# A change to a kernel

A Trainium2 kernel in raw Bass. Each change is traced through the code before it is run; then its result is given, and at the end why.

## The inputs

From the reference program:

~~~python
D_MODEL = 1024
BATCH = 1
SEQ = 512
DEPTH = 2
GRID_W = 64
MIX_WIDTH = 2 * D_MODEL
FOURIER_WIDTH = MIX_WIDTH // 2
N_FOURIER_GROUPS = 4
FOURIER_GROUP = FOURIER_WIDTH // N_FOURIER_GROUPS
ATTN_WIDTH = MIX_WIDTH - FOURIER_WIDTH
HEAD_DIM = 128
N_Q_HEADS = ATTN_WIDTH // HEAD_DIM
N_KV_HEADS = 2
Q_PER_KV = N_Q_HEADS // N_KV_HEADS
KV_WIDTH = N_KV_HEADS * HEAD_DIM
Q_BLOCK = 128
ROPE_THETA = 10000.0
ROPE_AXIS_DIM = HEAD_DIM // 2
RNN_WIDTH = MIX_WIDTH
N_RNN_BLOCKS = 16
RNN_BLOCK = RNN_WIDTH // N_RNN_BLOCKS
CONV_WIDTH = 4
CONV_LEFT = 2
RG_LRU_C = 8.0
NORM_EPS = 1e-6
EVEN_IN_WIDTH = 2 * FOURIER_WIDTH + ATTN_WIDTH + 2 * KV_WIDTH + ATTN_WIDTH
EVEN_SPLITS = (FOURIER_WIDTH,
               2 * FOURIER_WIDTH,
               2 * FOURIER_WIDTH + ATTN_WIDTH,
               2 * FOURIER_WIDTH + ATTN_WIDTH + KV_WIDTH,
               2 * FOURIER_WIDTH + ATTN_WIDTH + 2 * KV_WIDTH)
DEPTH_2 = 1
CHUNK = 64
EPS = 1e-6
GDN_HEADS = 8
GDN_DK = 128
def setup_inputs(seed=0):
    out = dict(first_inputs(seed))
    for name, value in second_inputs(seed + 1).items():
        if name != "x":
            out[name + "_2"] = value
    return out
def setup_inputs(seed=0):
    import zlib
    import numpy as np
    out = dict(_drawn_inputs(seed))
    spreads = {}
    factors = {'q_gain': 8.0,
     'k_gain': 4.675,
     'gate_a_b': 8.0,
     'gate_x_b': 5.785,
     'gdn_out_norm_w_2': 3.96,
     'hgrn_out_norm_w_2': 2.722,
     'norm_xattn_w_2': 5.196,
     'norm_mem_w_2': 5.15,
     'router_group_b_2': 64.0,
     'router_expert_b_2': 30.743,
     'final_norm_w_2': 7.628,
     'norm_ffn_w_2': 8.0}
    for name, (base, spread) in spreads.items():
        noise = np.random.default_rng([zlib.crc32(name.encode()), seed]).standard_normal(out[name].shape)
        drawn = base * np.exp(spread * noise) if base else spread * noise
        out[name] = jnp.asarray(drawn.astype(out[name].dtype))
    for name, factor in factors.items():
        out[name] = (out[name] * factor).astype(out[name].dtype)
    return out
~~~

## The kernel

This version passes the check below. Parts that the changes do not touch are left out, as marked.

~~~python
from contextlib import ExitStack
import numpy as np
import concourse.bass as bass
from concourse import mybir
F32 = mybir.dt.float32
F32R = mybir.dt.float32r
I32 = mybir.dt.int32
U32 = mybir.dt.uint32
ACT = mybir.ActivationFunctionType
ALU = mybir.AluOpType
AX = mybir.AxisListType
P = 128
SEQ = 512
NT = SEQ // P
D = 1024
KD = D // P
HD = 128
# ... lines 18 to 20 left out
NQ, NKV = 8, 2
RNN = 2048
RB = RNN // P
BATCH = 4
HEADS = 8
QC = 64
MEM = 256
XH, XD = 4, 256
# ... lines 29 to 31 left out
BLK = 64
NRB = SEQ // BLK
OVER = 2 * SEQ // BLK - 1
# ... lines 35 to 50 left out
    col = (s % grid_w).astype(np.float32)[:, None] * inv[None, :]
# ... lines 52 to 75 left out
def build(nc, io):
    ctx = ExitStack()
    sems = {}
    REUSED = {
# ... lines 80 to 88 left out
        "h_q": ("g_R4", 2 * HEADS),
# ... lines 90 to 96 stand in the diff
        "xa_sc": ("at_sc", NQ * NT),
        "xa_tr": ("at_tr", NQ * NT),
# ... lines 99 to 146 left out
    def after(name, n):
        return sem(name), (REUSED[name][1] + n if name in REUSED else n)
    def sem(name):
        if name in REUSED:
            name = REUSED[name][0]
        if name not in sems:
            sems[name] = ctx.enter_context(nc.semaphore(name))
        return sems[name]
# ... lines 155 to 169 left out
    def view(name, region, shape, dtype=F32, at=0):
        return nc.alloc_sbuf_tensor_at(name, shape, dtype, offset=regions + region * REG + at)
    masks = place("masks", [P, 13, P])
    ident, m_le, m_gt, m_addT, m_addS = (masks[:, k] for k in range(5))
# ... lines 174 to 184 left out
    psum = [ctx.enter_context(nc.psum_tensor(f"bank{b}", [P, 512], F32)) for b in range(8)]
# ... lines 186 to 190 left out
    units, panels = [], []
    split_of = []
    def unit(src, split=True):
# ... lines 194 to 201 left out
    def panel(srcs, evac, nj=4):
        us = [unit(s) for s in srcs]
        for u in us[:-1]:
            used_total[0] += 1
            u["free"] = ("unit_used", used_total[0])
        p = dict(units=[u["split"] for u in us], evac=evac, nj=nj, done=done_total[0], at=evac_total[evac])
        done_total[0] += nj
        evac_total[evac] += nj
        us[-1]["free"] = ("panel_done", done_total[0])
        panels.append(p)
        return len(panels) - 1
    def wcol(w, c0, k0=0, rows=D):
        return [w[k:k + 512, c0:c0 + 512].rearrange("(k p) n -> p k n", p=P) for k in range(k0, k0 + rows, 512)]
# ... lines 215 to 219 left out
    pn = {}
# ... lines 221 to 240 left out
    pn["i"] = [panel(wcol(w2, C2[3] + c), "A") for c in (0, 512)]
    pn["og_b"] = [panel(wcol(w2, C2[4] + c), "A") for c in (0, 512)]
# ... lines 243 to 251 stand in the diff
    xs = view("xs", 3, [P, NT, D])
# ... lines 253 to 278 left out
    qkvT = view("qkvT", 3, [P, 3 * HEADS, SEQ])
# ... lines 280 to 283 left out
    gs = [[view(f"gs{e}_{k}", 0, [P, 2, P], at=8192 * e + 1024 * k) for k in range(8)] for e in range(2)]
    nm16 = [view(f"nm16_{e}", 0, [P, 2, 2, P], at=8192 * e + 3072) for e in range(2)]
    nm2 = [view(f"nm2_{e}", 0, [P, 2, 2, P], at=8192 * e + 5120) for e in range(2)]
    u_tok = view("u_tok", 6, [P, NT, HEADS, P])
# ... lines 288 to 291 left out
    y_hi, y_lo = view("y_hi", 4, [P, KD, SEQ], F32R), view("y_lo", 5, [P, KD, SEQ], F32R)
# ... lines 293 to 299 stand in the diff
    hexp = view("hexp", 5, [P, HEADS, SEQ])
# ... lines 301 to 304 left out
    mem_tok, mem_xs = view("mem_tok", 5, [P, MEM // P, D]), view("mem_xs", 5, [P, MEM // P, D], at=8192)
    memT_hi, memT_lo = view("memT_hi", 6, [P, KD, MEM], F32R), view("memT_lo", 6, [P, KD, MEM], F32R, at=8192)
# ... lines 307 to 313 stand in the diff
    zeros = nc.alloc_sbuf_tensor_at("zeros", [P, P], F32, offset=rope_at + 3200)
# ... lines 315 to 358 left out
    y_rows = view("y_rows", 6, [BLK, D], at=4096)
    picked = [view(f"picked{t}", 1 + t // 2, [P, 2, D], at=8192 * (t % 2)) for t in range(NT)]
    last_gain = view("last_gain", 4, [P, D])
    G_EVEN, G_ODD, G_MIX, G_X, G_MEM, CONV_B, LB, LAM = 0, 8, 16, 24, 32, 40, 56, 72
    CONV_W, GATE_AB, GATE_XB, CONV2 = PAR1, PAR1 + 64, PAR1 + 96, PAR2
    SS, RS, DECAY, HALF, LBC, OML, ST, SUMS = 0, 4, 8, 40, 72, 80, 96, 136
    T0, T1, T2, T3 = 200, 232, 264, 296
    ABC, GG, BETA, NBETA, CUM, ECUM, EREST, SB, ELAST, L2, DEC8 = 328, 392, 424, 456, 488, 520, 552, 584, 616, 648, 712
    qk_gain = small[:, ABC:ABC + 2 * HD].rearrange("p (k d) -> p k d", d=HD)
    def col(c, n=1):
        return small[:, c:c + n]
    def pcol(c, n=1):
        return par[:, c:c + n]
    def f32(ap):
        return ap.bitcast(F32)
    class Chain:
# ... lines 375 to 379 left out
        def wait(self):
            self.eng.wait_ge(self.sem, self.n)
        def link(self, ins):
            self(ins)
            self.wait()
# ... lines 385 to 394 stand in the diff
    block = ctx.enter_context(nc.Block())
# ... lines 396 to 408 left out
                sp.dma_start(raw[s][:], u["src"]).then_inc(sem(f"raw_in{s}"), 16)
# ... lines 410 to 483 left out
        rows = OVER * BLK // 10
# ... lines 485 to 497 left out
        pool.wait_ge(sem("norm_rows"), rows_at["final"] + NT)
# ... lines 499 to 503 left out
                pool.wait_ge(sem("g_M"), 2 * (2 * h + e) + 2)
# ... lines 505 to 511 left out
                part(e, nm16[e][:, 0], 3).then_inc(sem("g_M128"), 1)
# ... lines 513 to 521 left out
        pool.wait_ge(sem("norm_rows"), rows_at["ffn"] + NT)
# ... lines 523 to 547 left out
            pool.wait_ge(sem("norm_rows"), rows_at["last"] + t + 1)
# ... lines 549 to 551 left out
    def _(pe):
        stage_n = [0]
        def stage(wait=True):
            stage_n[0] += 1
            if wait:
                together(pe, stage_n[0])
        def gemm(ps, act_in, feature, ntok=SEQ):
            for p in ps:
                pan = panels[p]
                if p >= 2:
                    old = panels[p - 2]
                    pe.wait_ge(sem("evac_act" if old["evac"] == "A" else "evac_dve"), old["at"] + old["nj"])
                for ui, m in enumerate(pan["units"]):
                    pe.wait_ge(sem("lo_done"), m + 1)
                    last_unit = ui == len(pan["units"]) - 1
                    wh, wl = w_hi[m % SPL], w_lo[m % SPL]
                    for j in range(pan["nj"]):
                        for k in range(4):
                            kk = 4 * ui + k
                            ah, al = act_in(kk)
                            first, last = kk == 0, last_unit and k == 3
                            if feature:
                                js = slice(j * P, j * P + P)
                                pairs = [(wh[:, k, js], ah), (wl[:, k, js], ah), (wh[:, k, js], al)]
                                out = psum[4 * (p % 2) + j][:, 0:ntok]
                            else:
                                js = slice(j * P, j * P + P)
                                pairs = [(ah[:, js], wh[:, k]), (ah[:, js], wl[:, k]), (al[:, js], wh[:, k])]
                                out = psum[4 * (p % 2) + j][:]
                            for x, (st, mv) in enumerate(pairs):
                                mm = pe.matmul(out, st, mv, start=first and x == 0, stop=last and x == 2)
                        if last_unit:
# ... lines 584 to 596 stand in the diff
        pe.wait_ge(sem("masks_in"), 32)
# ... lines 598 to 602 left out
        pe.wait_ge(sem("norm_lo"), feat_at["even"] + KD)
# ... lines 604 to 627 left out
        pe.wait_ge(sem("evac_act"), old["at"] + old["nj"])
# ... lines 629 to 637 left out
        stage(wait=False)
# ... lines 639 to 688 left out
        pe.wait_ge(sem("norm_lo"), feat_at["odd"] + KD)
# ... lines 690 to 703 left out
        stage(wait=False)
# ... lines 705 to 711 left out
        pe.wait_ge(sem("norm_lo"), feat_at["mix"] + KD)
        gemm(pn["qkv2"], hT, True)
        pe.wait_ge(sem("ab_lo"), 1)
        last = panels[pn["qkv2"][-1]]
        pe.wait_ge(sem("evac_dve"), last["at"] + last["nj"])
# ... lines 717 to 742 left out
        EE = (0, 1)
        def bank(e, b):
            return psum[4 * e + b]
        def two(e, b, at, f, inc=None):
            for c in range(2):
                mm = pe.matmul(bank(e, b)[:, at + c * P:at + c * P + P], *f(c), start=True, stop=True)
            if inc:
                mm.then_inc(sem(inc), 1)
        def two_T(e, b, at, f, inc=None):
            for c in range(2):
# ... lines 753 to 770 stand in the diff
            for e in EE:
# ... lines 772 to 786 left out
            for e in EE:
                pe.wait_ge(sem("g_8"), g(e) + 1)
# ... lines 789 to 795 stand in the diff
                    pe.wait_ge(sem(("g_R8", "g_J0", "g_J1")[lv]), g(e) + 1)
# ... lines 797 to 813 stand in the diff
# ... lines 814 to 833 left out
            if t < NT - 1:
                for h in range(HEADS):
                    mm = pe.matmul(psum[4 + h // 4][:, (h % 4) * P:(h % 4) * P + P], qkvT[:, 2 * HEADS + h, ts], vnew[:, h],
                                   start=True, stop=True)
# ... lines 838 to 857 stand in the diff
        gemm(pn["q"], hT, True)
        gemm(pn["i"], hT, False)
        last = panels[pn["i"][-1]]
        pe.wait_ge(sem("evac_act"), last["at"] + last["nj"])
        for h in range(HEADS):
            pe.wait_ge(*after("h_kd", h + 1))
            for t in range(NT):
                tr = pe.transpose(psum[h][:, t * P:t * P + P], forget[:, h, t * P:t * P + P], ident)
            tr.then_inc(sem("h_kdT"), 1)
# ... lines 867 to 873 left out
        for t in range(NT):
# ... lines 875 to 883 left out
            for h in range(HEADS):
# ... lines 885 to 895 left out
                if h % 4 == 3:
# ... lines 897 to 945 stand in the diff
# ... lines 946 to 949 left out
        for t in range(NT):
            pe.wait_ge(sem("norm_rows"), rows_at["ffn"] + t + 1)
            for f in range(KD):
                tr = pe.transpose(psum[f][:, t * P:t * P + P], xs[:, t, f * P:f * P + P], ident)
# ... lines 954 to 1041 left out
    def _(act):
        stage_n = [0]
        next_hi = [0]
        def stage(wait=True):
            stage_n[0] += 1
            act.activation(mark_a[0:1, 0:1], mark_a[0:1, 1:2], ACT.Copy).then_inc(sem("act_stage"), 1)
            if wait:
                together(act, stage_n[0])
# ... lines 1050 to 1058 left out
        def gemm(ps, evac, ahead=SPL):
            for x, p in enumerate(ps):
                m0 = panels[p]["units"][0]
                hi_to(m0 + 2)
                if x and evac:
                    read(ps[x - 1], x - 1, evac)
                hi_to(m0 + len(panels[p]["units"]))
            if ahead:
                hi_to(next_hi[0] + 1)
            if evac:
                read(ps[-1], len(ps) - 1, evac)
            hi_to(panels[ps[-1]]["units"][-1] + 1 + ahead)
        def read(p, x, evac):
            for j in range(panels[p]["nj"]):
                act.wait_ge(sem("panel_done"), panels[p]["done"] + j + 1)
                ins = evac(x, j, psum[4 * (p % 2) + j])
                if panels[p]["evac"] == "A":
# ... lines 1076 to 1091 stand in the diff
            act.activation(pcol(c, n), psum[k][:, 0:n], ACT.Copy).then_inc(sem("par_done"), 1)
        act.wait_ge(sem("lam_abs"), 1)
        act.activation(col(T1, 32), col(T0, 32), ACT.Exp, scale=-1.0).then_inc(sem("lam_exp"), 1)
# ... lines 1095 to 1122 left out
        stage(wait=False)
# ... lines 1124 to 1193 left out
        stage(wait=False)
# ... lines 1195 to 1197 left out
        act.wait_ge(sem("norm_rows"), rows_at["final"] + NT)
# ... lines 1199 to 1203 left out
            act.wait_ge(sem("evac_dve"), last["at"] + last["nj"])
# ... lines 1205 to 1224 left out
        act.activation(col(T1, 32), col(T1, 32), ACT.Exp, scale=-1.0).then_inc(sem("g_act"), 1)
# ... lines 1226 to 1228 left out
        act.activation(col(ECUM, 32), psum[0][:, 0:32], ACT.Exp).then_inc(sem("g_ecum"), 1)
        act.activation(col(EREST, 32), psum[1][:, 0:32], ACT.Exp).then_inc(sem("g_ecum"), 1)
        EE = (0, 1)
# ... lines 1232 to 1247 stand in the diff
            for e in EE:
# ... lines 1249 to 1251 left out
            for e in EE:
                act.wait_ge(sem("g_R4"), g(e) + 1)
                act.activation(nm2[e][:, 0], gbank(e, 3, 256), ACT.Copy).then_inc(sem("g_8"), 1)
            for lv in range(3):
# ... lines 1256 to 1265 stand in the diff
                act.wait_ge(*after("s_ope", 2 * t + hg + 1))
                act.activation(u_tok[:, t, 4 * hg:4 * hg + 4], psum[2 + hg][:].rearrange("p (h d) -> p h d", d=P),
                               ACT.Copy).then_inc(sem("s_o"), 1)
        def branch(b, w_panels):
            act.wait_ge(sem("o_var"), 1 + (1 if b == "b" else 0))
# ... lines 1271 to 1281 stand in the diff
        gemm(pn["f"], to(lambda x, j: forget[:, 4 * x + j], ACT.Sigmoid))
        gemm(pn["q"], to(lambda x, j: hqT[:, 4 * x + j], ACT.Copy, scale=HD ** -0.5))
# ... lines 1284 to 1292 left out
        for h in H8:
            act.wait_ge(*after("h_q", h + 1))
            act.activation(hexp[:, h], hcum[:, h], ACT.Exp, scale=-1.0).then_inc(sem("h_en"), 1)
        for h in H8:
# ... lines 1297 to 1303 stand in the diff
            for hg in range(2):
                act.wait_ge(*after("hs_ope", 2 * t + hg + 1))
                act.activation(hintra[:, t, 4 * hg:4 * hg + 4], psum[4 + 2 * (t % 2) + hg][:].rearrange("p (h d) -> p h d", d=P),
                               ACT.Copy).then_inc(sem("hs_o"), 1)
# ... lines 1308 to 1323 stand in the diff
            h, t = i // NT, i % NT
# ... lines 1325 to 1346 stand in the diff
        gemm(pn["xo"], None)
# ... lines 1348 to 1435 left out
    def _(dve):
        own = Chain(dve, "dve_own")
        stage_n = [0]
        next_lo = [0]
        def stage(wait=True):
            stage_n[0] += 1
            dve.memset(mark_d[0:1, 0:1], 0.0).then_inc(sem("dve_stage"), 1)
            if wait:
                together(dve, stage_n[0])
# ... lines 1445 to 1451 left out
        def gemm(ps, evac, ahead=SPL):
            for x, p in enumerate(ps):
                m0 = panels[p]["units"][0]
                lo_to(m0 + 2)
                if x and evac:
                    read(ps[x - 1], x - 1, evac)
                lo_to(m0 + len(panels[p]["units"]))
            if ahead:
                lo_to(next_lo[0] + 1)
            if evac:
                read(ps[-1], len(ps) - 1, evac)
            lo_to(panels[ps[-1]]["units"][-1] + 1 + ahead)
        def read(p, x, evac):
            for j in range(panels[p]["nj"]):
                dve.wait_ge(sem("panel_done"), panels[p]["done"] + j + 1)
                evac(x, j, psum[4 * (p % 2) + j]).then_inc(sem("evac_dve"), 1)
        def add_to(dst):
            def evac(x, j, bank):
# ... lines 1470 to 1476 stand in the diff
            dve.wait_ge(sem("norm_std"), norm_at[name] + 1)
            own.link(dve.reciprocal(col(RS, nt), col(RS, nt)))
            for t in range(nt):
                if gain is None:
                    ins = dve.tensor_scalar(out[:, t], src[:, t], col(RS + t), None, ALU.mult)
# ... lines 1482 to 1492 stand in the diff
            own.link(dve.tensor_tensor(e, e, tmp, ALU.mult))
# ... lines 1494 to 1537 left out
        last = panels[pn["qkv"][-1]]
        dve.wait_ge(sem("evac_act"), last["at"] + last["nj"])
# ... lines 1540 to 1635 left out
        stage(wait=False)
# ... lines 1637 to 1640 left out
        dve.wait_ge(sem("norm_rows"), rows_at["final"] + NT)
# ... lines 1642 to 1659 left out
        def th(c):
            return col(c, 32).rearrange("p (t h) -> p t h", h=HEADS)
# ... lines 1662 to 1683 left out
        EE = (0, 1)
        def gbank(e, b, at=0):
# ... lines 1686 to 1710 stand in the diff
                q = qkvT[:, h, cs(e)].rearrange("p (c j) -> p c j", j=P)
                dve.tensor_tensor(q, q, gs[e][0][:], ALU.mult).then_inc(sem("g_qdec"), 1)
# ... lines 1713 to 1723 left out
            grow("g_R4pe", 3, "g_R4")
# ... lines 1725 to 1737 stand in the diff
# ... lines 1738 to 1758 left out
        def branch(b, w_panels):
# ... lines 1760 to 1769 left out
            own.wait()
            for t in range(NT):
# ... lines 1772 to 1785 stand in the diff
                def evac(x, j, bank):
                    f = 4 * x + j
# ... lines 1788 to 1793 stand in the diff
# ... lines 1794 to 1797 left out
        last = panels[pn["q"][-1]]
        dve.wait_ge(sem("evac_act"), last["at"] + last["nj"])
# ... lines 1800 to 1809 left out
        for h in H8:
# ... lines 1811 to 1815 left out
            own.wait()
            dve.tensor_tensor(cum, col(T0 + 8 * h, 8).unsqueeze(2).to_broadcast([P, SEQ // QC, QC]), cum, ALU.subtract).then_inc(sem("h_d"), 1)
# ... lines 1818 to 1824 stand in the diff
                              m_hgrn.unsqueeze(1).to_broadcast([P, NT, P]), ALU.mult)
# ... lines 1826 to 1840 left out
# ... lines 1841 to 1877 stand in the diff
# ... lines 1878 to 1947 left out
        for dst, of in ((eid, iota[:, 0:NE]), (first, start[:])):
# ... lines 1949 to 2033 left out
    io = {name: nc.dram_tensor(name, a.shape, mybir.dt.from_np(a.dtype), kind="ExternalInput").ap()
          for name, a in arrays.items()}
# ... lines 2036 to 2039 left out
~~~

## The check

Each version is built for the chip and then run in the instruction-level simulator with its race detector on. The run must end, and the outputs must be finite and agree with the reference within bounds. A version can fail by a data race, a semaphore race, a deadlock, NaN or inf, wrong values, a read of memory that it has not written, or a refusal by the build. The simulator fills memory that was never written with NaN and refuses most reads of bytes that still belong to an earlier tile.

## Change 1, to the kernel above

~~~diff
--- before.py
+++ after.py
@@ -90,7 +90,6 @@
         "h_d": ("g_R8", 2 * HEADS),
         "h_kd": ("g_J0", 2 * HEADS),
         "hs_S": ("g_J1", 2 * HEADS),
-        "h_kdT": ("g_row", 2 * HEADS),
         "h_in": ("g_gram", 2 * HEADS),
         "hs_kv": ("g_qk", 2 * HEADS),
         "hs_ope": ("g_NT", 2 * HEADS),
@@ -243,9 +242,9 @@
     pn["gate_b"] = [panel(wcol(w2, C2[6] + c), "A") for c in (0, 512)]
     pn["br_b"] = [panel(wcol(io["w_branch_b_2"][0], c), "D") for c in (0, 512)]
     pn["mix_out"] = [panel(wcol(io["w_out_2"][0], c), "D") for c in (0, 512)]
-    pn["xq"] = [panel(wcol(io["xattn_wq_2"][0], c), "A") for c in (0, 512)]
     pn["xk"] = [panel(wcol(io["xattn_wkv_2"][0], c), "A") for c in (0, 512)]
     pn["xv"] = [panel(wcol(io["xattn_wkv_2"][0], D + c), "A", nj=MEM // P) for c in (0, 512)]
+    pn["xq"] = [panel(wcol(io["xattn_wq_2"][0], c), "A") for c in (0, 512)]
     pn["xo"] = [panel(wcol(io["xattn_wo_2"][0], c), "D") for c in (0, 512)]
     resid = view("resid", 0, [P, NT, D])
     hT_hi, hT_lo = view("hT_hi", 1, [P, KD, SEQ], F32R), view("hT_lo", 2, [P, KD, SEQ], F32R)
@@ -293,7 +292,7 @@
     osq = {"a": view("osq_a", 0, [P, HEADS, P]), "b": view("osq_b", 6, [P, HEADS, P])}
     merged = view("merged", 7, [P, KD, SEQ])
     gate_b = view("gate_b", 6, [P, KD, SEQ])
-    mg_hi, mg_lo = view("mg_hi", 3, [P, KD, SEQ], F32R), view("mg_lo", 4, [P, KD, SEQ], F32R)
+    mg_hi, mg_lo = view("mg_hi", 3, [P, KD, SEQ], F32R), view("mg_lo", 1, [P, KD, SEQ], F32R)
     forget = view("forget", 0, [P, HEADS, SEQ])
     hqT = view("hqT", 3, [P, HEADS, SEQ])
     hv = view("hv", 4, [P, NT, D])
@@ -307,7 +306,7 @@
     xqT, xkT = view("xqT", 3, [P, KD, SEQ]), view("xkT", 4, [P, KD, MEM])
     xv = view("xv", 4, [P, MEM // P, D], at=8192)
     xpT = [view(f"xpT{b}", 7, [P, MEM // P, SEQ], at=4096 * b) for b in range(2)]
-    xprobs = [view(f"xprobs{b}", 7, [P, MEM], at=8192 + 1024 * b) for b in range(2)]
+    xprobs = [view(f"xprobs{b}", 7, [P, MEM], at=8192 + 1024 * b) for b in range(4)]
     xo_hi, xo_lo = view("xo_hi", 5, [P, KD, SEQ], F32R), view("xo_lo", 6, [P, KD, SEQ], F32R)
     scan_mask = nc.alloc_sbuf_tensor_at("scan_mask", [P, SEQ], F32, offset=rope_at)
     out_norm = nc.alloc_sbuf_tensor_at("out_norm", [P, 2, HD], F32, offset=rope_at + 2048)
@@ -385,10 +384,12 @@
     unit_free = {u["split"]: u["free"] for u in units if u["split"] is not None}
     rows_at, norm_at, feat_at = {}, {}, {}
     r = n = f = 0
-    for name, tiles, features in (("even", NT, KD), ("odd", NT, KD), ("final", NT, 0), ("mix", NT, KD), ("x", NT, KD),
-                                  ("mem", MEM // P, KD), ("ffn", NT, 0), ("last", NT, 0)):
+    for name, tiles, features in (("even", NT, KD), ("odd", NT, KD), ("final", NT, 0), ("mix", NT, KD), ("mem", MEM // P, KD),
+                                  ("x", NT, KD), ("ffn", NT, 0), ("last", NT, 0)):
         rows_at[name], norm_at[name], feat_at[name] = r, n, f
         r, n, f = r + tiles, n + 1, f + features
+    def mem_bank(f):
+        return psum[4 * (pn["xk"][0] % 2) + f // 2][:, (f % 2) * MEM:(f % 2) * MEM + MEM]
     def together(eng, k):
         eng.wait_ge(sem("act_stage"), k)
         eng.wait_ge(sem("dve_stage"), k)
@@ -584,13 +585,12 @@
                             mm.then_inc(sem("panel_done"), 1)
                     if not last_unit:
                         mm.then_inc(sem("unit_used"), 1)
-        def norm(name, nt=NT):
-            for t in range(nt):
+        def norm(name):
+            for t in range(NT):
                 pe.wait_ge(sem("norm_rows"), rows_at[name] + t + 1)
                 for f in range(KD):
-                    src = mem_xs if name == "mem" else xs
-                    tr = pe.transpose(psum[f][:, t * P:t * P + P], src[:, t, f * P:f * P + P], ident)
-                    if t == nt - 1:
+                    tr = pe.transpose(psum[f][:, t * P:t * P + P], xs[:, t, f * P:f * P + P], ident)
+                    if t == NT - 1:
                         tr.then_inc(sem("norm_T"), 1)
         def hT(k):
             return hT_hi[:, k], hT_lo[:, k]
@@ -753,18 +753,21 @@
                 mm = pe.transpose(bank(e, b)[:, at + c * P:at + c * P + P], f(c), ident)
             if inc:
                 mm.then_inc(sem(inc), 1)
+        def tile(h, f, e, c):
+            t = 2 * e + c
+            return qkvT[:, f * HEADS + h, t * P:t * P + P]
+        def rows_gram(h):
+            for e in EE:
+                two(e, 0, 0, lambda c: (col(GG + (2 * e + c) * HEADS + h).to_broadcast([P, P]), m_le))
+                two(e, 0, 256, lambda c: (tile(h, 1, e, c), tile(h, 1, e, c)), "g_gram")
+        def keys_queries(h):
+            for e in EE:
+                two(e, 2, 0, lambda c: (tile(h, 1, e, c), tile(h, 0, e, c)), "g_qk")
+        rows_gram(0)
+        keys_queries(0)
         for h in range(HEADS):
             def g(e):
                 return 2 * h + e
-            def tile(f, e, c):
-                t = 2 * e + c
-                return qkvT[:, f * HEADS + h, t * P:t * P + P]
-            for e in EE:
-                if h:
-                    pe.wait_ge(sem("g_uw"), 2 * (g(e) - 2) + 2)
-                two(e, 0, 0, lambda c: (col(GG + (2 * e + c) * HEADS + h).to_broadcast([P, P]), m_le), "g_row")
-                two(e, 1, 0, lambda c: (tile(1, e, c), tile(1, e, c)), "g_gram")
-                two(e, 2, 0, lambda c: (tile(1, e, c), tile(0, e, c)), "g_qk")
             for e in EE:
                 pe.wait_ge(sem("g_M"), 2 * g(e) + 2)
                 two_T(e, 3, 0, lambda c: gs[e][2][:, c], "g_NT")
@@ -789,7 +792,6 @@
                 pe.wait_ge(sem("g_R4"), g(e) + 1)
                 two(e, 0, 0, lambda c: (nm2[e][:, 0, c], gs[e][7][:, c]), "g_R8pe")
             for lv in range(3):
-                off = (gs, gs, nm16)[lv]
                 b1, b2 = ((1, 2), (3, 0), (1, 2))[lv]
                 for e in EE:
                     o = (gs[e][0], gs[e][1], nm16[e][:, 0])[lv]
@@ -797,17 +799,23 @@
                     pe.wait_ge(sem(("g_M32", "g_M64", "g_M128")[lv]), g(e) + 1)
                     two_T(e, b1, 0, lambda c: gs[e][7][:, c])
                     two(e, b1, 256, lambda c: (o[:, c], gs[e][7][:, c]), f"g_TYpe{lv}")
+                if lv == 2 and h + 1 < HEADS:
+                    rows_gram(h + 1)
                 for e in EE:
                     pe.wait_ge(sem(f"g_TY{lv}"), g(e) + 1)
                     two(e, b2, 0, lambda c: (nm2[e][:, 0, c], nm2[e][:, 1, c]), f"g_Jpe{lv}")
             for e in EE:
-                two_T(e, 3, 0, lambda c: tile(1, e, c))
-                two_T(e, 3, 256, lambda c: tile(2, e, c), "g_kvT")
+                two_T(e, 3, 0, lambda c: tile(h, 1, e, c))
+                two_T(e, 3, 256, lambda c: tile(h, 2, e, c), "g_kvT")
             for e in EE:
                 pe.wait_ge(sem("g_J2"), g(e) + 1)
                 pe.wait_ge(sem("g_kv"), g(e) + 1)
-                two(e, 0, 0, lambda c: (gs[e][7][:, c], nm2[e][:, 1, c]))
-                two(e, 0, 256, lambda c: (nm2[e][:, 0, c], gs[e][7][:, c]), "g_uwpe")
+                two(e, 1, 0, lambda c: (gs[e][7][:, c], nm2[e][:, 1, c]))
+                two(e, 1, 256, lambda c: (nm2[e][:, 0, c], gs[e][7][:, c]), "g_uwpe")
+            if h + 1 < HEADS:
+                keys_queries(h + 1)
+                for e in EE:
+                    pe.wait_ge(sem("g_uw"), 2 * g(e) + 2)
         stage()
         for t in range(NT):
             s_in = gstate[t % 2]
@@ -838,20 +846,25 @@
                     if h % 4 == 3:
                         mm.then_inc(sem("s_ds"), 1)
         def branch(b, w_panels):
-            last = panels[pn["gate_" + b][-1]]
-            pe.wait_ge(sem("evac_act"), last["at"] + last["nj"])
             o = u_tok[:].rearrange("p t h d -> p t (h d)") if b == "a" else hintra[:].rearrange("p t h d -> p t (h d)")
-            for t in range(NT):
-                pe.wait_ge(sem("y_rows"), t + 1 + (NT if b == "b" else 0))
-                for f in range(KD):
-                    tr = pe.transpose(psum[f][:, t * P:t * P + P], o[:, t, f * P:f * P + P], ident)
-                    if t == NT - 1:
-                        tr.then_inc(sem("y_T"), 1)
+            gate = pn["gate_" + b]
+            gemm(gate[0:1], hT, True)
+            for half in range(2):
+                last = panels[(pn["og_" + b] + gate)[1 + half]]
+                pe.wait_ge(sem("evac_act"), last["at"] + last["nj"])
+                for t in range(NT):
+                    pe.wait_ge(sem("y_rows"), t + 1 + (NT if b == "b" else 0))
+                    for f in range(4):
+                        c = (4 * half + f) * P
+                        tr = pe.transpose(psum[4 * (gate[1 - half] % 2) + f][:, t * P:t * P + P], o[:, t, c:c + P], ident)
+                        if t == NT - 1:
+                            tr.then_inc(sem("y_T"), 1)
+            pe.wait_ge(sem("y_lo"), 4 + (KD if b == "b" else 0))
+            gemm(gate[1:2], hT, True)
             pe.wait_ge(sem("y_lo"), KD + (KD if b == "b" else 0))
             gemm(w_panels, lambda k: (y_hi[:, k], y_lo[:, k]), True)
         stage()
         gemm(pn["og_a"], hT, False)
-        gemm(pn["gate_a"], hT, True)
         branch("a", pn["br_a"])
         stage()
         gemm(pn["f"], hT, True)
@@ -897,49 +910,61 @@
                     mm.then_inc(sem("hs_ope"), 1)
         stage()
         gemm(pn["og_b"], hT, False)
-        gemm(pn["gate_b"], hT, True)
         branch("b", pn["br_b"])
         stage()
-        pe.wait_ge(*after("mg_lo", 2))
-        gemm(pn["mix_out"], lambda k: (mg_hi[:, k], mg_lo[:, k]), False)
-        stage()
-        norm("x")
-        pe.wait_ge(sem("norm_lo"), feat_at["x"] + KD)
-        norm("mem", MEM // P)
+        def merged_in(k):
+            if k % 4 == 0:
+                pe.wait_ge(*after("mg_lo", k // 4 + 1))
+            return mg_hi[:, k], mg_lo[:, k]
+        gemm(pn["mix_out"], merged_in, False)
+        stage(wait=False)
+        last = panels[pn["mix_out"][0]]
+        pe.wait_ge(sem("evac_dve"), last["at"] + last["nj"])
+        for t in range(MEM // P):
+            pe.wait_ge(sem("norm_rows"), rows_at["mem"] + t + 1)
+            for f in range(KD):
+                tr = pe.transpose(mem_bank(f)[:, t * P:t * P + P], mem_xs[:, t, f * P:f * P + P], ident)
+                if t == MEM // P - 1:
+                    tr.then_inc(sem("norm_T"), 1)
         pe.wait_ge(sem("norm_lo"), feat_at["mem"] + KD)
         def memT(k):
             return memT_hi[:, k], memT_lo[:, k]
-        gemm(pn["xq"], hT, True)
         gemm(pn["xk"], memT, True, MEM)
         gemm(pn["xv"], memT, False)
+        last = panels[pn["xv"][-1]]
+        pe.wait_ge(sem("evac_act"), last["at"] + last["nj"])
+        norm("x")
+        pe.wait_ge(sem("norm_lo"), feat_at["x"] + KD)
+        gemm(pn["xq"], hT, True)
         stage()
         n_x = XH * NT
         def xscores(i):
             h, t = i // NT, i % NT
-            if i >= 2:
-                pe.wait_ge(*after("xa_exp", i - 1))
+            if i >= 4:
+                pe.wait_ge(*after("xa_exp", i - 3))
             for c in range(2):
-                mm = pe.matmul(psum[i % 2][:, 0:MEM], xqT[:, 2 * h + c, t * P:t * P + P], xkT[:, 2 * h + c],
+                mm = pe.matmul(psum[i % 4][:, 0:MEM], xqT[:, 2 * h + c, t * P:t * P + P], xkT[:, 2 * h + c],
                                start=c == 0, stop=c == 1)
             mm.then_inc(sem("xa_sc"), 1)
         def xattend(h):
             pe.wait_ge(*after("xa_pT", NT * (h + 1)))
-            if h >= 2:
-                pe.wait_ge(*after("xa_lo", 2 * (h - 2) + 2))
+            if h:
+                pe.wait_ge(*after("xa_lo", 2 * h))
             for c in range(2):
                 for m in range(MEM // P):
-                    mm = pe.matmul(psum[4 + 2 * (h % 2) + c][:], xv[:, m, h * XD + c * P:h * XD + c * P + P], xpT[h % 2][:, m],
+                    mm = pe.matmul(psum[6 + c][:], xv[:, m, h * XD + c * P:h * XD + c * P + P], xpT[h % 2][:, m],
                                    start=m == 0, stop=m == MEM // P - 1)
                 mm.then_inc(sem("xa_av"), 1)
-        xscores(0)
+        for i in range(3):
+            xscores(i)
         for i in range(n_x):
-            if i + 1 < n_x:
-                xscores(i + 1)
+            if i + 3 < n_x:
+                xscores(i + 3)
             pe.wait_ge(*after("xa_norm", i + 1))
             if i >= 2:
                 pe.wait_ge(*after("xa_pT", i - 1))
             for m in range(MEM // P):
-                tr = pe.transpose(psum[2 + i % 2][:, m * P:m * P + P], xprobs[i % 2][:, m * P:m * P + P], ident)
+                tr = pe.transpose(psum[4 + i % 2][:, m * P:m * P + P], xprobs[i % 4][:, m * P:m * P + P], ident)
             tr.then_inc(sem("xa_tr"), 1)
             if i % NT == 1 and i >= NT:
                 xattend(i // NT - 1)
@@ -1076,16 +1101,21 @@
                     ins.then_inc(sem("evac_act"), 1)
         def to(dst, func=ACT.Copy, **kw):
             return lambda x, j, bank: act.activation(dst(x, j), bank[:], func, **kw)
-        def norm(name, src, g, hi, nt=NT):
+        def norm_rows(name, src, nt=NT):
             for t in range(nt):
                 act.activation((mem_xs if name == "mem" else xs)[:, t], src[:, t], ACT.Square,
                                accum_out=col(SS + t)).then_inc(sem("norm_ss"), 1)
             act.wait_ge(sem("norm_var"), norm_at[name] + 1)
             act.activation(col(RS, nt), col(SS, nt), ACT.Sqrt).then_inc(sem("norm_std"), 1)
+        def norm_T(name, g, hi, nt=NT):
+            for f in range(KD):
+                act.wait_ge(sem("norm_T"), feat_at[name] + f + 1)
+                bank = mem_bank(f) if name == "mem" else psum[f][:]
+                act.activation(hi[:, f], bank, ACT.Copy, scale=pcol(g + f)).then_inc(sem("norm_hi"), 1)
+        def norm(name, src, g, hi):
+            norm_rows(name, src)
             if hi is not None:
-                for f in range(KD):
-                    act.wait_ge(sem("norm_T"), feat_at[name] + f + 1)
-                    act.activation(hi[:, f], psum[f][:, 0:nt * P], ACT.Copy, scale=pcol(g + f)).then_inc(sem("norm_hi"), 1)
+                norm_T(name, g, hi)
         hi_to(2)
         for k, (n, c) in enumerate(((104, 0), (128, PAR1), (96, PAR2))):
             act.wait_ge(sem("par_T"), k + 1)
@@ -1232,16 +1262,20 @@
         def gbank(e, b, at=0, n=256):
             return psum[4 * e + b][:, at:at + n].rearrange("p (x c j) -> p x c j", c=2, j=P) if n == 512 \
                 else psum[4 * e + b][:, at:at + n].rearrange("p (c j) -> p c j", j=P)
+        def exp_rows(h):
+            for e in EE:
+                act.wait_ge(sem("g_gram"), 2 * h + e + 1)
+                act.activation(gs[e][0][:], gbank(e, 0), ACT.Exp).then_inc(sem("g_EB"), 1)
+        def decays(h):
+            for e in EE:
+                act.wait_ge(sem("g_D"), 2 * (2 * h + e) + 2)
+                act.activation(gs[e][2][:], gs[e][2][:], ACT.Exp, scale=-1.0).then_inc(sem("g_dec"), 1)
+                act.activation(gs[e][1][:], gs[e][1][:], ACT.Exp).then_inc(sem("g_dec"), 1)
+        exp_rows(0)
+        decays(0)
         for h in range(HEADS):
             def g(e):
                 return 2 * h + e
-            for e in EE:
-                act.wait_ge(sem("g_row"), g(e) + 1)
-                act.activation(gs[e][0][:], gbank(e, 0), ACT.Exp).then_inc(sem("g_EB"), 1)
-            for e in EE:
-                act.wait_ge(sem("g_D"), 2 * g(e) + 2)
-                act.activation(gs[e][2][:], gs[e][2][:], ACT.Exp, scale=-1.0).then_inc(sem("g_dec"), 1)
-                act.activation(gs[e][1][:], gs[e][1][:], ACT.Exp).then_inc(sem("g_dec"), 1)
             for e in EE:
                 act.wait_ge(sem("g_2pe"), g(e) + 1)
                 act.activation(nm2[e][:], gbank(e, 0, 0, 512), ACT.Copy).then_inc(sem("g_2"), 1)
@@ -1256,10 +1290,13 @@
                 for e in EE:
                     act.wait_ge(sem(f"g_TYpe{lv}"), g(e) + 1)
                     act.activation(nm2[e][:], gbank(e, (1, 3, 1)[lv], 0, 512), ACT.Copy).then_inc(sem(f"g_TY{lv}"), 1)
+            if h + 1 < HEADS:
+                exp_rows(h + 1)
+                decays(h + 1)
             for e in EE:
                 act.wait_ge(sem("g_uwpe"), g(e) + 1)
-                act.activation(u_tok[:, 2 * e:2 * e + 2, h], gbank(e, 0), ACT.Copy).then_inc(sem("g_uw"), 1)
-                act.activation(qkvT[:, HEADS + h, 256 * e:256 * e + 256], psum[4 * e][:, 256:512], ACT.Copy).then_inc(sem("g_uw"), 1)
+                act.activation(u_tok[:, 2 * e:2 * e + 2, h], gbank(e, 1), ACT.Copy).then_inc(sem("g_uw"), 1)
+                act.activation(qkvT[:, HEADS + h, 256 * e:256 * e + 256], psum[4 * e + 1][:, 256:512], ACT.Copy).then_inc(sem("g_uw"), 1)
         stage()
         for t in range(NT):
             for hg in range(2):
@@ -1271,11 +1308,18 @@
             act.activation(col(ST, 32), col(ST, 32), ACT.Sqrt).then_inc(sem("o_std"), 1)
             gemm(pn["og_" + b], to(lambda x, j: og[:, j, x * 512:x * 512 + 512], ACT.Silu))
             dst = merged if b == "a" else gate_b
-            gemm(pn["gate_" + b], to(lambda x, j: dst[:, 4 * x + j], ACT.Sigmoid))
+            gate = pn["gate_" + b]
+            gemm(gate[0:1], to(lambda x, j: dst[:, j], ACT.Sigmoid))
             for f in range(KD):
                 act.wait_ge(sem("y_T"), f + 1 + (KD if b == "b" else 0))
-                act.activation(y_hi[:, f], psum[f][:], ACT.Copy).then_inc(sem("y_hi"), 1)
+                act.activation(y_hi[:, f], psum[4 * (gate[1 - f // 4] % 2) + f % 4][:], ACT.Copy).then_inc(sem("y_hi"), 1)
+            gemm(gate[1:2], to(lambda x, j: dst[:, 4 + j], ACT.Sigmoid))
             gemm(w_panels, None)
+            if b == "b":
+                last = panels[w_panels[0]]
+                for k in range(2):
+                    act.wait_ge(sem("evac_dve"), last["at"] + 4 * k + 4)
+                    act.activation(mg_hi[:, 4 * k:4 * k + 4], merged[:, 4 * k:4 * k + 4], ACT.Copy).then_inc(sem("mg_hi"), 1)
         stage()
         branch("a", pn["br_a"])
         stage()
@@ -1297,7 +1341,7 @@
             act.wait_ge(*after("h_d", h + 1))
             act.activation(hcum[:, h], hcum[:, h], ACT.Exp).then_inc(sem("h_ed"), 1)
         for h in H8:
-            act.wait_ge(*after("h_kdT", h + 1))
+            act.wait_ge(sem("h_kdT"), h + 1)
             act.activation(hkd[:, h], psum[h][:].rearrange("p (t d) -> p t d", d=P), ACT.Copy).then_inc(sem("h_kdev"), 1)
         stage()
         for t in range(NT):
@@ -1308,16 +1352,18 @@
         stage()
         branch("b", pn["br_b"])
         stage()
-        for k in range(2):
-            act.activation(mg_hi[:, 4 * k:4 * k + 4], merged[:, 4 * k:4 * k + 4], ACT.Copy).then_inc(sem("mg_hi"), 1)
+        act.wait_ge(*after("mem_in", 16))
+        norm_rows("mem", mem_tok, MEM // P)
         gemm(pn["mix_out"], None)
-        stage()
-        norm("x", resid, G_X, hT_hi)
-        act.wait_ge(*after("mem_in", 16))
-        norm("mem", mem_tok, G_MEM, memT_hi, MEM // P)
-        gemm(pn["xq"], to(lambda x, j: xqT[:, 4 * x + j]))
+        stage(wait=False)
+        norm_T("mem", G_MEM, memT_hi, MEM // P)
+        last = panels[pn["mix_out"][-1]]
+        act.wait_ge(sem("evac_dve"), last["at"] + last["nj"])
+        norm_rows("x", resid)
         gemm(pn["xk"], lambda x, j, bank: act.activation(xkT[:, 4 * x + j], bank[:, 0:MEM], ACT.Copy))
         gemm(pn["xv"], to(lambda x, j: xv[:, j, x * 512:x * 512 + 512]))
+        norm_T("x", G_X, hT_hi)
+        gemm(pn["xq"], to(lambda x, j: xqT[:, 4 * x + j]))
         stage()
         n_x = XH * NT
         def xevac(i):
@@ -1325,22 +1371,23 @@
             act.wait_ge(*after("xa_tr", i + 1))
             if h >= 2:
                 act.wait_ge(*after("xa_av", 2 * (h - 2) + 2))
-            act.activation(xpT[h % 2][:, :, t * P:t * P + P], psum[2 + i % 2][:, 0:MEM].rearrange("p (k s) -> p k s", s=P),
+            act.activation(xpT[h % 2][:, :, t * P:t * P + P], psum[4 + i % 2][:, 0:MEM].rearrange("p (k s) -> p k s", s=P),
                            ACT.Copy).then_inc(sem("xa_pT"), 1)
         def xhead_hi(h):
             for c in range(2):
                 act.wait_ge(*after("xa_av", 2 * h + c + 1))
-                act.activation(xo_hi[:, 2 * h + c], psum[4 + 2 * (h % 2) + c][:], ACT.Copy).then_inc(sem("xa_hi"), 1)
+                act.activation(xo_hi[:, 2 * h + c], psum[6 + c][:], ACT.Copy).then_inc(sem("xa_hi"), 1)
         for i in range(n_x):
             act.wait_ge(*after("xa_max", i + 1))
+            if i >= 4:
+                act.wait_ge(*after("xa_tr", i - 3))
+            act.activation(xprobs[i % 4][:], psum[i % 4][:, 0:MEM], ACT.Exp, bias=col(T0 + i), scale=XD ** -0.5,
+                           accum_out=col(SUMS + i)).then_inc(sem("xa_exp"), 1)
             if i >= 2:
-                act.wait_ge(*after("xa_tr", i - 1))
-            act.activation(xprobs[i % 2][:], psum[i % 2][:, 0:MEM], ACT.Exp, bias=col(T0 + i), scale=XD ** -0.5,
-                           accum_out=col(SUMS + i)).then_inc(sem("xa_exp"), 1)
-            if i:
-                xevac(i - 1)
+                xevac(i - 2)
             if i % NT == 3 and i >= NT:
                 xhead_hi(i // NT - 1)
+        xevac(n_x - 2)
         xevac(n_x - 1)
         xhead_hi(XH - 1)
         stage()
@@ -1470,7 +1517,7 @@
                 d = dst[:, j, x * 512:x * 512 + 512]
                 return dve.tensor_tensor(d, bank[:], d, ALU.add)
             return evac
-        def norm(name, src, g, hi, lo, nt=NT, rows=None, gain=None):
+        def norm_rows(name, src, nt=NT, rows=None, gain=None):
             out = rows if rows is not None else (mem_xs if name == "mem" else xs)
             dve.wait_ge(sem("norm_ss"), rows_at[name] + nt)
             dve.tensor_scalar(col(SS, nt), col(SS, nt), 1.0 / D, EPS, ALU.mult, ALU.add).then_inc(sem("norm_var"), 1)
@@ -1482,11 +1529,15 @@
                 else:
                     ins = dve.scalar_tensor_tensor(out[:, t], src[:, t], col(RS + t), gain[:], ALU.mult, ALU.mult)
                 ins.then_inc(sem("norm_rows"), 1)
+        def norm_T(name, g, hi, lo, nt=NT):
+            for f in range(KD):
+                dve.wait_ge(sem("norm_hi"), feat_at[name] + f + 1)
+                bank = mem_bank(f) if name == "mem" else psum[f][:]
+                dve.scalar_tensor_tensor(lo[:, f], bank, pcol(g + f), f32(hi[:, f]), ALU.mult, ALU.subtract).then_inc(sem("norm_lo"), 1)
+        def norm(name, src, g, hi, lo, **kw):
+            norm_rows(name, src, **kw)
             if hi is not None:
-                for f in range(KD):
-                    dve.wait_ge(sem("norm_hi"), feat_at[name] + f + 1)
-                    dve.scalar_tensor_tensor(lo[:, f], psum[f][:, 0:nt * P], pcol(g + f), f32(hi[:, f]),
-                                             ALU.mult, ALU.subtract).then_inc(sem("norm_lo"), 1)
+                norm_T(name, g, hi, lo)
         def softplus(z, e, out, tmp, n):
             own.link(dve.tensor_scalar(tmp, e, 2.0, None, ALU.add))
             own.link(dve.reciprocal(tmp, tmp))
@@ -1686,25 +1737,31 @@
             return psum[4 * e + b][:, at:at + 256].rearrange("p (c j) -> p c j", j=P)
         def mask2(m):
             return m.unsqueeze(1).to_broadcast([P, 2, P])
+        def per_tok(h, c, e):
+            return th(c)[:, 2 * e:2 * e + 2, h:h + 1].to_broadcast([P, 2, P])
+        def exponents(h):
+            for e in EE:
+                diff = nm16[e][:, 1]
+                dve.wait_ge(sem("g_EB"), 2 * h + e + 1)
+                if h:
+                    dve.wait_ge(sem("g_M128"), 2 * h + e - 1)
+                own.link(dve.tensor_tensor(diff, gbank(e, 0), per_tok(h, CUM, e), ALU.subtract))
+                dve.tensor_tensor(gs[e][2][:], diff, mask2(m_addS), ALU.add).then_inc(sem("g_D"), 1)
+                dve.tensor_tensor(gs[e][1][:], diff, mask2(m_addT), ALU.add).then_inc(sem("g_D"), 1)
+                own(dve.tensor_copy(th(ELAST)[:, 2 * e:2 * e + 2, h:h + 1], gs[e][0][:, :, P - 1:P]))
+        def scaled_gram(h):
+            for e in EE:
+                dve.wait_ge(sem("g_dec"), 2 * (2 * h + e) + 2)
+                for c in range(2):
+                    dve.scalar_tensor_tensor(gs[e][2][:, c], gbank(e, 0, 256)[:, c], col(NBETA + (2 * e + c) * HEADS + h),
+                                             gs[e][2][:, c], ALU.mult, ALU.mult).then_inc(sem("g_M"), 1)
+        exponents(0)
+        scaled_gram(0)
         for h in range(HEADS):
             def g(e):
                 return 2 * h + e
-            def per_tok(c, e):
-                return col(c, 32).rearrange("p (t h) -> p t h", h=HEADS)[:, 2 * e:2 * e + 2, h:h + 1].to_broadcast([P, 2, P])
             def cs(e):
                 return slice(256 * e, 256 * e + 256)
-            for e in EE:
-                dve.wait_ge(sem("g_EB"), g(e) + 1)
-                own.link(dve.tensor_tensor(gs[e][7][:], gbank(e, 0), per_tok(CUM, e), ALU.subtract))
-                dve.tensor_tensor(gs[e][2][:], gs[e][7][:], mask2(m_addS), ALU.add).then_inc(sem("g_D"), 1)
-                dve.tensor_tensor(gs[e][1][:], gs[e][7][:], mask2(m_addT), ALU.add).then_inc(sem("g_D"), 1)
-                own(dve.tensor_copy(th(ELAST)[:, 2 * e:2 * e + 2, h:h + 1], gs[e][0][:, :, P - 1:P]))
-            for e in EE:
-                dve.wait_ge(sem("g_dec"), 2 * g(e) + 2)
-                dve.wait_ge(sem("g_gram"), g(e) + 1)
-                for c in range(2):
-                    dve.scalar_tensor_tensor(gs[e][2][:, c], gbank(e, 1)[:, c], col(NBETA + (2 * e + c) * HEADS + h),
-                                             gs[e][2][:, c], ALU.mult, ALU.mult).then_inc(sem("g_M"), 1)
             for e in EE:
                 dve.wait_ge(sem("g_qk"), g(e) + 1)
                 own(dve.tensor_tensor(intraT[:, h, 2 * e:2 * e + 2], gbank(e, 2), gs[e][1][:], ALU.mult))
@@ -1725,13 +1782,17 @@
             grow("g_R8pe", 0, "g_R8")
             grow("g_Jpe0", 2, "g_J0")
             grow("g_Jpe1", 0, "g_J1")
+            if h + 1 < HEADS:
+                exponents(h + 1)
             grow("g_Jpe2", 2, "g_J2")
             for e in EE:
                 dve.wait_ge(sem("g_kvT"), g(e) + 1)
-                own(dve.tensor_tensor(nm2[e][:, 0], gbank(e, 3), per_tok(SB, e), ALU.mult))
+                own(dve.tensor_tensor(nm2[e][:, 0], gbank(e, 3), per_tok(h, SB, e), ALU.mult))
                 vs = qkvT[:, 2 * HEADS + h, cs(e)].rearrange("p (c j) -> p c j", j=P)
-                own(dve.tensor_tensor(vs, gbank(e, 3), per_tok(EREST, e), ALU.mult))
-                dve.tensor_tensor(nm2[e][:, 1], gbank(e, 3, 256), per_tok(BETA, e), ALU.mult).then_inc(sem("g_kv"), 1)
+                own(dve.tensor_tensor(vs, gbank(e, 3), per_tok(h, EREST, e), ALU.mult))
+                dve.tensor_tensor(nm2[e][:, 1], gbank(e, 3, 256), per_tok(h, BETA, e), ALU.mult).then_inc(sem("g_kv"), 1)
+            if h + 1 < HEADS:
+                scaled_gram(h + 1)
         stage()
         for t in range(NT):
             s_in, s_out = gstate[t % 2], gstate[(t + 1) % 2]
@@ -1772,14 +1833,16 @@
                 own(dve.tensor_tensor(o[:, t], o[:, t], w, ALU.mult))
             own.wait()
             gemm(pn["og_" + b], None)
-            gemm(pn["gate_" + b], None)
             last = panels[pn["og_" + b][-1]]
             dve.wait_ge(sem("evac_act"), last["at"] + last["nj"])
             for t in range(NT):
                 dve.tensor_tensor(o[:, t], o[:, t], og[:, t].rearrange("p (h d) -> p h d", d=HD), ALU.mult).then_inc(sem("y_rows"), 1)
+            gate = pn["gate_" + b]
+            gemm(gate[0:1], None)
             for f in range(KD):
                 dve.wait_ge(sem("y_hi"), f + 1 + (KD if b == "b" else 0))
-                dve.tensor_tensor(y_lo[:, f], psum[f][:], f32(y_hi[:, f]), ALU.subtract).then_inc(sem("y_lo"), 1)
+                dve.tensor_tensor(y_lo[:, f], psum[4 * (gate[1 - f // 4] % 2) + f % 4][:], f32(y_hi[:, f]), ALU.subtract).then_inc(sem("y_lo"), 1)
+            gemm(gate[1:2], None)
             if b == "a":
                 gemm(w_panels, lambda x, j, bank: dve.tensor_tensor(merged[:, 4 * x + j], bank[:], merged[:, 4 * x + j], ALU.mult))
             else:
@@ -1788,6 +1851,10 @@
                     own.link(dve.tensor_tensor(gate_b[:, f], bank[:], gate_b[:, f], ALU.mult))
                     return dve.tensor_tensor(merged[:, f], merged[:, f], gate_b[:, f], ALU.add)
                 gemm(w_panels, evac)
+                for k in range(2):
+                    dve.wait_ge(*after("mg_hi", k + 1))
+                    dve.tensor_tensor(mg_lo[:, 4 * k:4 * k + 4], merged[:, 4 * k:4 * k + 4], f32(mg_hi[:, 4 * k:4 * k + 4]),
+                                      ALU.subtract).then_inc(sem("mg_lo"), 1)
         stage()
         branch("a", pn["br_a"])
         stage()
@@ -1818,7 +1885,7 @@
         for h in H8:
             dve.wait_ge(*after("h_ed", h + 1))
             dve.tensor_tensor(forget[:, h], forget[:, h], hcum[:, h], ALU.mult).then_inc(sem("h_kd"), 1)
-        dve.wait_ge(*after("h_kdT", HEADS))
+        dve.wait_ge(sem("h_kdT"), HEADS)
         for h in H8:
             dve.wait_ge(*after("h_in", h + 1))
             dve.tensor_tensor(hintra[:, :, h], psum[h][:].rearrange("p (t j) -> p t j", j=P),
@@ -1841,37 +1908,36 @@
         stage()
         branch("b", pn["br_b"])
         stage()
-        for k in range(2):
-            dve.wait_ge(*after("mg_hi", k + 1))
-            dve.tensor_tensor(mg_lo[:, 4 * k:4 * k + 4], merged[:, 4 * k:4 * k + 4], f32(mg_hi[:, 4 * k:4 * k + 4]),
-                              ALU.subtract).then_inc(sem("mg_lo"), 1)
+        dve.wait_ge(*after("mem_in", 16))
+        norm_rows("mem", mem_tok, MEM // P)
         dve.wait_ge(sem("h_back"), 16)
         gemm(pn["mix_out"], add_to(resid))
-        stage()
-        norm("x", resid, G_X, hT_hi, hT_lo)
-        dve.wait_ge(*after("mem_in", 16))
-        norm("mem", mem_tok, G_MEM, memT_hi, memT_lo, MEM // P)
-        gemm(pn["xq"], None)
+        stage(wait=False)
+        norm_T("mem", G_MEM, memT_hi, memT_lo, MEM // P)
+        norm_rows("x", resid)
         gemm(pn["xk"], None)
         gemm(pn["xv"], None)
+        norm_T("x", G_X, hT_hi, hT_lo)
+        gemm(pn["xq"], None)
         stage()
         n_x = XH * NT
         def xrow_max(i):
             dve.wait_ge(*after("xa_sc", i + 1))
-            own.link(dve.tensor_reduce(col(T0 + i), psum[i % 2][:, 0:MEM], AX.X, ALU.max))
+            own.link(dve.tensor_reduce(col(T0 + i), psum[i % 4][:, 0:MEM], AX.X, ALU.max))
             dve.tensor_scalar(col(T0 + i), col(T0 + i), -XD ** -0.5, None, ALU.mult).then_inc(sem("xa_max"), 1)
         def xhead_lo(h):
             for c in range(2):
                 dve.wait_ge(*after("xa_hi", 2 * h + c + 1))
-                dve.tensor_tensor(xo_lo[:, 2 * h + c], psum[4 + 2 * (h % 2) + c][:], f32(xo_hi[:, 2 * h + c]),
+                dve.tensor_tensor(xo_lo[:, 2 * h + c], psum[6 + c][:], f32(xo_hi[:, 2 * h + c]),
                                   ALU.subtract).then_inc(sem("xa_lo"), 1)
         xrow_max(0)
+        xrow_max(1)
         for i in range(n_x):
-            if i + 1 < n_x:
-                xrow_max(i + 1)
+            if i + 2 < n_x:
+                xrow_max(i + 2)
             dve.wait_ge(*after("xa_exp", i + 1))
             own.link(dve.reciprocal(col(SUMS + i), col(SUMS + i)))
-            dve.tensor_scalar(xprobs[i % 2][:], xprobs[i % 2][:], col(SUMS + i), None, ALU.mult).then_inc(sem("xa_norm"), 1)
+            dve.tensor_scalar(xprobs[i % 4][:], xprobs[i % 4][:], col(SUMS + i), None, ALU.mult).then_inc(sem("xa_norm"), 1)
             if i % NT == 3 and i >= NT:
                 xhead_lo(i // NT - 1)
         xhead_lo(XH - 1)
~~~

### Trace

1. Hunks in order.
- `REUSED`: `h_kdT` loses its alias `g_row` and becomes its own semaphore.
- Panels: `xq` moves after `xk`, `xv`.
- `mg_lo` moves from region 4 to region 1; `xprobs` grows to 4 buffers in region 7.
- Norm order: `mem` before `x`; new `mem_bank(f)`.
- PE `norm` loses `nt`.
- PE GDN loop: `rows_gram` writes both halves of bank 0 and increments `g_gram`; `keys_queries` uses bank 2; both are prefetched for h+1; `g_uwpe` moves to bank 1; the `g_uw` wait moves to the loop's end.
- PE `branch`: gate gemm split around the y transposes.
- PE `mix_out`, mem, x: `merged_in`, `stage(wait=False)`, new order; attention uses banks 0-3, 4-5, 6-7.
- ACT and DVE: matching norm splits, `exp_rows`, `decays`, `exponents`, `scaled_gram`, `diff = nm16[e][:, 1]`, moved `mg_hi`/`mg_lo`, attention lags.

2. `h_kdT`. PE increments `sem("h_kdT")` once per head from 0. ACT waits h+1 and DVE waits 8, both now through `sem`. The counts match.

3. Does PE's `rows_gram(h+1)` overwrite bank 0 too early? Its previous writer is `g_Jpe1` (b2 = 0 at lv 1), read by `grow("g_Jpe1", 0, "g_J1")`. The lv 2 loop waits `g_J1 >= g(e)+1` for both e before `rows_gram`, which closes this. The next printed write to bank 0 is in head h+1, behind `g_M >= 2*g(e)+2`, which `scaled_gram` increments after its bank 0 reads. `g_gram` still totals 16, as its alias offset requires.

4. ACT and DVE on bank 0: ACT `exp_rows` reads it and increments `g_EB`; DVE `exponents` waits for `g_EB >= 2h+e+1`. `scaled_gram` lost its `g_gram` wait, but `g_dec` follows `g_D`, `g_EB` and `g_gram` in a chain.

5. Is `gs[e][0]` free when `exp_rows(h+1)` writes it? PE reads it at lv 0 as `o`, and ACT has already waited for `g_TYpe0`. `decays(h+1)` and `exponents(h+1)` write `gs[e][1]`, which PE read at lv 1, before the `g_gram` increment that heads the chain. For `gs[e][2]` the pool reader is covered by `g_M128 >= 2h+e-1`: for h=1, e=0 that is 1, the increment of head 0, e=0.

6. `diff = nm16[e][:, 1]` sits at 3072+1024 = 4096, aliasing `gs[e][4]`. PE's lv 2 operand `nm16[e][:, 0]` is at 3072, a different kilobyte. Other users of these bytes are in lines left out.

7. Can the prefetch deadlock? ACT order is `g_TY2`, `exp_rows`, `decays`, then `g_uw`. DVE order is `exponents`, `g_J2`, `g_kv`, `scaled_gram`. PE issues `rows_gram` before waiting on `g_TY2`. `decays` needs only `exponents`, which needs only `g_EB` and the old `g_M128`. No cycle forms.

8. Banks 1 and 2. The `g_uwpe` write to bank 1 follows the `g_TY2` wait, so ACT has finished reading it. `keys_queries(h+1)` writes bank 2 after `g_J2` for both e. PE then waits `g_uw >= 2g(e)+2`, so ACT's read of `nm`-derived bank 1 ends before head h+1.

9. `branch`. Panel parity: og0, og1, gate0, gate1, br0, br1 alternate, so gate0 shares banks with og0 and gate1 with og1. Half 0 writes gate1's banks after the evac of list index 1 (og1); half 1 writes gate0's banks after index 2 (gate0). `gemm(gate[1:2])` follows `y_lo >= 4`; br0 follows `y_lo >= 8`. ACT reads `gate[1 - f//4]`, the same banks. ACT's gate0 evac precedes its `y_hi` copies, and DVE's `lo_to(... + ahead)` precedes `y_rows`; the freeing lines of `lo_to` are left out. DVE's read of `merged[:, 4:8]` in br1's evac follows PE's p-2 wait on gate1's evac.

10. `mg_hi` (region 3) and `mg_lo` (region 1, over `hT_hi`). ACT waits `evac_dve >= at+4` and `at+8`, the two br_b panels. DVE writes `mg_lo` after br1's evac, when PE's last `hT` read (gate1) is complete by matmul order. `merged_in` is called for kk=0 and kk=4 in every j, waiting on offsets 1 and 2; harmless repeats.

11. Mem norm rows. `mem_tok` and `mem_xs` are in region 5 with `y_lo`. ACT and DVE write `mem_xs` after `stage()`; PE's br_b reads finished before the evacs preceding that stage. The issuer of the `mem_in` DMA is in lines left out, and this diff does not touch it; the wait for it now stands one stage earlier.

12. Mem transposes. Four panels back, `mix_out[0]` has the parity of `xk[0]` (mix0, mix1, xk0). PE waits for mix0's `evac_dve` before writing `mem_bank`. `mem_bank(0)` and `mem_bank(1)` are columns 0:256 and 256:512 of one bank; likewise 2/3, 4/5, 6/7.

13. Do two engines meet on one bank in the mem `norm_T`? PE's last pass, t=1, writes f=0 and increments `norm_T`, then writes f=1 into the same bank. ACT waits only `norm_T >= feat_at["mem"] + 1` and reads `mem_bank(0)`. Nothing orders this read against PE's f=1 transpose, which is the very next PE instruction. The bytes differ, the bank and all four quadrants are the same.

14. The same holds between readers. DVE waits `norm_hi >= feat_at + 1` and reads `mem_bank(0)`, while ACT, after `norm_T >= feat_at + 2`, reads `mem_bank(1)` in that bank. No wait links them. The Trainium skill, PSUM — Partial Sum Buffer, states that any two engines on one bank and quadrant collide, at disjoint columns and read against read included. The old code used `psum[f]`, one bank per feature, so this exposure is new and unordered on every schedule.

15. After it. `gemm(pn["xk"])` follows `norm_lo >= feat_at["mem"] + 8`. `norm("x")` follows xv1's `evac_act`, and ACT's earlier evacs of xv0 and xk precede that in its queue. `hT_hi` overwrites `mg_lo` after ACT's wait on mix1's evac. `xkT` and `xv` in region 4 no longer meet `mg_lo`. `memT` (region 6, over `gate_b`) is written after the stage that ends branch b.

16. Attention. `xscores(i)` into bank i%4 waits `xa_exp >= i-3`, the exp of i-4. Transposes into bank 4+i%2 wait `xa_pT >= i-1`, from `xevac(i-2)`, which ACT issues after exp(i); PE has issued scores through i+3, needing exp(i-1) only. `xattend(0)` at i=5 needs `xa_pT >= 4`, issued at ACT's i=5. `xattend(1)` at i=9 needs `xa_lo >= 2`, issued at DVE's i=7. `xhead_hi(0)` at ACT's i=7 needs `xattend(0)`, already reachable. The tail `xevac(14)`, `xevac(15)` brings `xa_pT` to 16. `xprobs` ends at 12288 bytes in region 7.

17. Weighing. The GDN, branch and attention hunks close on printed waits. The one fault the printed lines show is steps 13-14: PE's write and ACT's read, then ACT's and DVE's reads, share a PSUM bank with no order between them. The unseen `mem_in` issuer and users of `nm16[e][:, 1]` remain open but undecidable here. The forecast is a data race of the PSUM bank-conflict kind in the mem `norm_T`.

Verdict before the run: it fails with a data race (chance of passing: 30 in 100).

### Result

The version failed with a data race.

~~~text
PsumBankConflict: PSUM bank conflict (core 0): Activation READ(bank4) and the earlier PE WRITE(bank4) both use PSUM bank 4, partitions 0-31, and nothing orders them: the earlier instruction is PE instruction #6831 and engine Activation is only synchronized with PE instructions through #6830.
Prior Instruction I-8937 :  PE Matmult out=[dt.float32@bank4_set+384:[[512, 128], [1, 128]]] in=[dt.float32@masks_57_set:[[1664, 128], [1, 128]], dt.float32@mem_xs_152_set+1152:[[2048, 128], [1, 128]]] start_tensor_calc=True stop_tensor_calc=True is_transpose=True tile_size=(128, 128) tile_position=(0, 0)  update:S[norm_T]++1
Current Instruction I-12436 : ACT Activation wait:S[norm_T]>=25 out=[dt.float32r@memT_hi_153_set:[[2048, 128], [1, 256]]] in=[dt.float32@bank4_set:[[512, 128], [1, 256]], 0, dt.float32@par_59_set+32:[[328, 128], [1, 1]], 0] func=ActivationFunctionType.Copy  update:S[norm_hi]++1
~~~

## Trying a fix

Steps 13 and 14 found this. The wait `norm_T`>=25 is `feat_at["mem"]` 24 plus 1; the PE write at bank4+384 is feature 1, counted 26. ACT must wait for both features of a bank, and DVE for both `norm_hi` counts.

~~~diff
--- before.py
+++ after.py
@@ -1110,5 +1110,5 @@
         def norm_T(name, g, hi, nt=NT):
             for f in range(KD):
-                act.wait_ge(sem("norm_T"), feat_at[name] + f + 1)
+                act.wait_ge(sem("norm_T"), feat_at[name] + (f | 1 if name == "mem" else f) + 1)
                 bank = mem_bank(f) if name == "mem" else psum[f][:]
                 act.activation(hi[:, f], bank, ACT.Copy, scale=pcol(g + f)).then_inc(sem("norm_hi"), 1)
@@ -1532,5 +1532,5 @@
         def norm_T(name, g, hi, lo, nt=NT):
             for f in range(KD):
-                dve.wait_ge(sem("norm_hi"), feat_at[name] + f + 1)
+                dve.wait_ge(sem("norm_hi"), feat_at[name] + (f | 1 if name == "mem" else f) + 1)
                 bank = mem_bank(f) if name == "mem" else psum[f][:]
                 dve.scalar_tensor_tensor(lo[:, f], bank, pcol(g + f), f32(hi[:, f]), ALU.mult, ALU.subtract).then_inc(sem("norm_lo"), 1)
~~~

For `mem` the waits become 26, 26, 28, 28, up to 32, so PE has left a bank before ACT reads it, and ACT has left it before DVE does. PE raises all eight counts without waiting for ACT, and ACT without waiting for DVE, so no cycle forms; the last wait is still feature 7's count. The other norms keep their waits. The main risk is a fault after this point that the stop hid, in the x norm or the attention. Chance of passing: 86 in 100.

The patched version passed the check.

The run confirms that the two `norm_T` waits together clear the mem norm and that nothing later in the check fails; the patched version was not run on a chip. The DVE wait was not tested alone. The patch cures the fault. What it removes is only overlap on one mem bank, which the rule forbids in any case; engines may still work on different mem banks at once. Another place is `mem_bank` over eight banks, at the price of PE also waiting for `mix_out[1]`'s `evac_dve`.

## Why change 1 failed

The deciding rule comes from the Trainium skill, PSUM — Partial Sum Buffer: two engines on one bank and quadrant at once collide, even at disjoint columns. A chip would raise `PSUM_COLLISION` and could read wrong data if the two overlap (not run). The earlier kernel was protected by `psum[f]`, one bank per feature, so a wait for the feature's own count was enough.

The trace in hindsight. Step 13 decided it, naming the pair that the message reports; step 14 found the ACT and DVE collision that the patched version also closes. Step 12 opens with "Four panels back"; by its own list `mix_out[0]` stands two panels before `xk[0]`, and the parity conclusion holds. Steps 6, 9 and 11 rested on left-out lines (users of `nm16[e][:, 1]`, `lo_to`, the `mem_in` issuer). The patched version changes only the two `norm_T` waits, so those doubts are settled for the simulator's check, not for the chip.

To carry over. When a change packs two outputs into one PSUM bank, check that every two accesses to the same bank and quadrant by different engines, reads included, are ordered one way or the other. A wait that counts only the producer of the reader's own columns does not order the read against accesses to the other columns that come after that producer.
